# A change to a kernel

A Trainium2 kernel in raw Bass. Each change is traced through the code before it is run; then its result is given, and at the end why.

## The inputs

From the reference program:

~~~python
D_MODEL = 1024
BATCH = 1
SEQ = 256
DEPTH = 1
CHUNK = 64
D_CONV = D_MODEL
CONV_WIDTH = 31
D_SGU = D_MODEL
SGU_BLOCK = 128
SGU_GROUPS = 8
SGU_GROUP_DIM = D_SGU // SGU_GROUPS
D_IN = 2 * D_CONV + 2 * D_SGU + 2 * D_MODEL
SPLITS = (D_CONV, 2 * D_CONV, 2 * D_CONV + 2 * D_SGU, 2 * D_CONV + 2 * D_SGU + D_MODEL)
N_EXPERTS = 32
TOP_K = 4
D_EXPERT = D_MODEL
SWIGLU_LIMIT = 7.0
SWIGLU_ALPHA = 1.702
MOE_BLOCK = 128
LN_EPS = 1e-5
DEEPNORM_ALPHA = float((2 * DEPTH) ** 0.25)
DEEPNORM_BETA = float((8 * DEPTH) ** -0.25)
RET_WIDTH = D_MODEL
RET_HEADS = 8
RET_HEAD_DIM = RET_WIDTH // RET_HEADS
RET_CHUNK = 128
ROPE_BASE = 10000.0
LRU_WIDTH = D_MODEL
LRU_BLOCKS = 8
LRU_BLOCK_DIM = LRU_WIDTH // LRU_BLOCKS
LRU_C = 8.0
CONV_WIDTH_2 = 4
MIX_WIDTH = RET_WIDTH + LRU_WIDTH
IN_SPLITS = (RET_WIDTH, 2 * RET_WIDTH, 3 * RET_WIDTH, 4 * RET_WIDTH, 4 * RET_WIDTH + LRU_WIDTH)
IN_WIDTH = 4 * RET_WIDTH + 2 * LRU_WIDTH
NORM_EPS = 1e-6
DEPTH_3 = 2
N_MIXERS = 2
def setup_inputs(seed=0):
    out = dict(first_inputs(seed))
    for name, value in second_inputs(seed + 1).items():
        if name != "x":
            out[name + "_2"] = value
    for name, value in third_inputs(seed + 2).items():
        if name != "x":
            out[name + "_3"] = value
    return out
def setup_inputs(seed=0):
    import zlib
    import numpy as np
    out = dict(_drawn_inputs(seed))
    spreads = {}
    factors = {'b_in': 6.262,
     'conv_b': 8.0,
     'ln_a_g': 7.749,
     'ln_a_b': 8.0,
     'b_a': 8.0,
     'ln_v_g': 8.0,
     'ln_v_b': 8.0,
     'b_s': 4.489,
     'b_b': 8.0,
     'b_out': 3.607,
     'b_router': 7.708,
     'b_gu': 5.667,
     'b_dn': 8.0,
     'conv_b_2': 2.85,
     'gate_a_b_2': 33.825,
     'gate_x_b_2': 8.0,
     'gla_norm_3': 5.39,
     'gla_head_gain_3': 37.019,
     's5_norm_3': 48.888,
     's5_lam_re_3': 64.0,
     's5_lam_im_3': 32.232,
     's5_log_dt_3': 32.832,
     's5_b_re_3': 45.808,
     's5_b_im_3': 45.088,
     's5_c_re_3': 44.368,
     's5_c_im_3': 45.592,
     's5_b_glu_3': 59.282,
     'final_norm_3': 30.79}
    for name, (base, spread) in spreads.items():
        noise = np.random.default_rng([zlib.crc32(name.encode()), seed]).standard_normal(out[name].shape)
        drawn = base * np.exp(spread * noise) if base else spread * noise
        out[name] = __import__('jax').numpy.asarray(drawn.astype(out[name].dtype))
    for name, factor in factors.items():
        out[name] = (out[name] * factor).astype(out[name].dtype)
    return out
~~~

## The kernel

This version passes the check below. Parts that the changes do not touch are left out, as marked.

~~~python
from contextlib import ExitStack
import numpy as np
import concourse.bass as bass
from concourse import mybir
F32 = mybir.dt.float32
I32 = mybir.dt.int32
U32 = mybir.dt.uint32
ALU = mybir.AluOpType
ACT = mybir.ActivationFunctionType
P = 128
T = 256
TT = T // P
D = 1024
KT = D // P
CH = 512
RING = 6
NV = 2
ROW = TT * D
CONV1, CONV2 = 31, 4
NE, TOPK = 32, 4
BLK = 64
XBLK = 32
XMAX = (T - BLK) // XBLK
ALPHA = float(2 ** 0.25)
# ... lines 25 to 33 left out
C_ID, C_TRI, C_SLOT = 0, 128, 256
C_E = C_SLOT + 4 * P
C_T = C_E + NE
# ... lines 37 to 41 left out
def constants():
# ... lines 43 to 45 left out
    c[:, C_SLOT:C_SLOT + P] = np.arange(P) % BLK
    c[:, C_SLOT + P:C_SLOT + P + (XMAX + 1) * XBLK] = BLK + np.arange((XMAX + 1) * XBLK)
    c[:, C_E:C_E + NE] = np.arange(NE)
# ... lines 49 to 68 left out
def plan():
    units = []
    def add(name, kind, mat, cols, rows=1):
# ... lines 72 to 74 left out
    mod("sc1", 1)
    mod("sh1", 0)
# ... lines 77 to 89 left out
    mod("sc2", 4)
    mod("sh2", 3)
# ... lines 92 to 118 left out
TRANSPOSES = [("params", 2), ("ws", 2), ("h1", 4), ("yb", 4), ("conv", 4), ("ya", 4), ("m", 4), ("h2", 4),
              ("xn", 4), ("q", 4), ("k", 4), ("yr", 4), ("hg", 4), ("kend", 1), ("og", 8), ("hs", 4)]
MODS = {"sc1": (0, 1), "sh1": (1, 0), "g1": (2, 2), "sc2": (3, 4), "sh2": (4, 3), "g2": (5, 5)}
# ... lines 122 to 126 left out
def build(nc, A, out):
    units = plan()
    pre = sum(len(u[2]) for u in units[:[u[0] for u in units].index("moe")])
    assert pre % RING == 0
    UNIT, first_chunk, no, n = {}, {}, 0, 0
    for name, kind, chunks in units:
        if kind == "moe":
            n += 6 * NE
# ... lines 135 to 145 left out
    with ExitStack() as ctx:
# ... lines 147 to 150 left out
        W = sb("W", [P, RING, KT, CH])
        V = sb("V", [P, NV, D])
        BIG = sb("BIG", [P, 10 * ROW])
        X = sb("X", [P, TT, D])[:]
        K = sb("K", [P, C_N])
# ... lines 156 to 166 left out
        OW = sb("OW", [P, T])
        ONES, WGR = OW[:, 0:P], OW[:, P:T].rearrange("p (k r) -> p k r", k=KT)
        TAB2 = sb("TAB2", [P, D])
        MISC = sb("MISC", [P, 6 * P])
        LS = sb("LS", [P, 6, KT])
        DC4 = sb("DC4", [P, GLA_H, T // GLA_C])
        PS = ctx.enter_context(nc.psum_tensor("PS", [P, 8, CH], F32))
        def flat(i, n=1):
            return BIG[:, i * ROW:(i + n) * ROW]
# ... lines 176 to 179 left out
        def half(i, h):
            return BIG[:, i * ROW + h * D:i * ROW + (h + 1) * D]
        ident = K[:, C_ID:C_ID + P]
# ... lines 183 to 185 left out
        w_landed = [sem(f"w_landed{i}") for i in range(RING)]
# ... lines 187 to 193 left out
        def ev(name):
            if name not in S:
                S[name] = sem(name)
            return S[name]
        block = ctx.enter_context(nc.Block())
        n5 = UNIT["su0"][3]
        def slot_no(n):
            return n % RING if n < n5 else (n5 - 4 + (n - n5) % 4) % RING
        def load_count(n):
            if n < n5:
                return 16 * (n // RING + 1)
            return 16 * ((n5 - 1 - slot_no(n)) // RING + 1 + (n - n5) // 4 + 1)
# ... lines 206 to 228 left out
        def bt(v):
            return v.unsqueeze(1).to_broadcast([P, TT, v.shape[1]])
# ... lines 231 to 239 left out
        def layer_norm(dve, dst, src):
# ... lines 241 to 246 left out
            for t in range(TT):
                dve.tensor_scalar(dst[:, t, :], src[:, t, :], MV[:, t, 0:1], RS[:, t:t + 1],
                                  ALU.subtract, ALU.mult)
            dve.drain()
        def rms_norm(dve, dst, src, gain):
# ... lines 252 to 259 left out
            for t in range(TT):
                ins = dve.scalar_tensor_tensor(dst[:, t, :], src[:, t, :], RS[:, t:t + 1], gain, ALU.mult, ALU.mult)
# ... lines 262 to 266 left out
        def copy_columns(act, name, dst, kts=KT):
            per = kts // 4
            for b in range(TT * per):
                t, h = b // per, b % per
                act.wait_ge(tp_ready, TB[name] + b + 1)
# ... lines 272 to 277 stand in the diff
            sp.dma_start(X, A["x"][0].rearrange("(t p) d -> p t d", p=P)).then_inc(x_landed, 16)
            sp.wait_ge(param_landed, 16 * N_PARAM)
# ... lines 280 to 290 stand in the diff
                                    .then_inc(w_landed[j], 16)
# ... lines 292 to 303 stand in the diff
            sp.dma_start(out[0].rearrange("(t p) d -> p t d", p=P), X).then_inc(ev("result_stored"), 16)
            sp.wait_ge(ev("result_stored"), 16)
        HT, HT2, HN, AUX, CV, U, VV, GA, GB = 0, 1, 2, 3, 4, 5, 6, 7, 8
        WST = half(AUX, 0).rearrange("p (g i) -> p g i", g=8)
        CB = half(AUX, 1)[:, 0:KT * 32].rearrange("p (k m) -> p k m", k=KT)
        BM = TAB2[0:48, CH:CH + P]
        SPREAD = TAB2[:, 0:CH].rearrange("p (q m) -> p q m", q=4)
        MODROW = MISC[:].rearrange("p (j c) -> p j c", c=T)
        WSR = half(GB, 0).rearrange("p (g i) -> p g i", g=8)
        PVR = BIG[:, CV * ROW:CV * ROW + 5 * P].rearrange("p (a b) -> p a b", a=5)
        LDT = BIG[:, CV * ROW + 5 * P:CV * ROW + 5 * P + 2]
        MA, MB = half(9, 0), half(9, 1)
        H2, H2T, YOUT = row(0), col(1), row(2)
        BGU = BIG[0:2 * NE, 4 * ROW:4 * ROW + D]
        E5 = 5 * ROW
        XET = BIG[:, E5:E5 + 512].rearrange("p (k s) -> p k s", k=KT)
        ACTT = BIG[:, E5 + 512:E5 + 1024].rearrange("p (k s) -> p k s", k=KT)
        YE = BIG[:, E5 + 1024:E5 + 1536]
        G = BIG[:, E5 + 1536:E5 + 1664].rearrange("p (t s) -> p t s", t=TT)
        GW = BIG[:, E5 + 1664:E5 + 1920].rearrange("p (t s) -> p t s", t=TT)
# ... lines 324 to 330 stand in the diff
        YEX = BIG[:, 3 * ROW + 1024:3 * ROW + 1280]
        ZW = BIG[:, 3 * ROW + 1536:3 * ROW + 1664]
        E6 = 6 * ROW
        GT, SG, UP = (BIG[:, E6 + i * 512:E6 + (i + 1) * 512] for i in range(3))
        SC = BIG[:, E6 + 1536:E6 + 1792]
# ... lines 336 to 340 left out
        BDN = BIG[0:NE, 7 * ROW:7 * ROW + D]
        E7 = 7 * ROW + D
        def small(i, n=NE, tt=TT):
# ... lines 344 to 349 left out
        TABF = BIG[0:1, E7 + 768:E7 + 768 + 4 * NE].rearrange("p (a e) -> p a e", a=4)
        PWX = BIG[:, E7 + 960:E7 + 964].rearrange("p (a t) -> p a t", a=2)
        TABI = BIG[0:1, E7 + 896:E7 + 896 + 2 * NE].rearrange("p (a e) -> p a e", a=2).bitcast(I32)
        WMT = BIG[0:NE, 8 * ROW:8 * ROW + T].rearrange("p (t s) -> p t s", t=TT)
        XC, R2, I2, QT, GLC = col(8), col(9), col(1), col(1), col(7)
        XLC, Q2, K2, V2 = col(5), row(2), row(3), row(4)
        GW2 = BIG[:, 6 * ROW:7 * ROW].rearrange("p (a n o) -> p a n o", a=2, n=8)
        KT2, GR, O2, YRT = col(8), row(5), row(0), col(3)
        DEC = BIG[:, 6 * ROW:6 * ROW + 8 * 384].rearrange("p (h q) -> p h q", h=8)
        SCT = BIG[:, 6 * ROW + 3072:6 * ROW + 3072 + 768].rearrange("p (b q) -> p b q", b=2)
        GQ = BIG[:, ROW:ROW + D].rearrange("p (h t) -> p h t", h=4)
        GK = BIG[:, ROW + D:2 * ROW].rearrange("p (h t) -> p h t", h=4)
        GV = BIG[:, 2 * ROW:4 * ROW].rearrange("p (t d) -> p t d", t=TT)
        GZ = BIG[:, 4 * ROW:6 * ROW].rearrange("p (t d) -> p t d", t=TT)
# ... lines 364 to 367 left out
        KR = BIG[:, 8 * ROW:8 * ROW + 512]
        KD = BIG[:, 8 * ROW + 512:8 * ROW + D].rearrange("p (h s) -> p h s", h=4)
        ATT = half(8, 1).rearrange("p (t h c) -> p t h c", t=TT, h=4)
        GS = BIG[:, 9 * ROW:10 * ROW].rearrange("p (h e) -> p h e", h=4)
        OG = [flat(6), flat(7)]
        OGT = BIG[:, 2 * ROW:4 * ROW].rearrange("p (k t) -> p k t", t=T)
        MASK = MISC[:, 0:GLA_C].bitcast(I32)
# ... lines 375 to 377 left out
        RT = BIG[0:GLA_R, 7 * ROW:7 * ROW + T]
        U16, Z16, G16 = col(1, 2), col(3, 2), col(5, 2)
        BB = BIG[:, 7 * ROW:9 * ROW].rearrange("p (a g s i) -> p a g s i", a=2, g=S5_G, s=2)
        BRAW = W[:, slot_no(n5 - 5)].rearrange("p k n -> p (k n)").rearrange("p (a g i) -> p a g i", a=4, g=S5_G)
        CT = W[:, slot_no(n5 - 6)].rearrange("p k n -> p (k n)").rearrange("p (a g i) -> p a g i", a=4, g=S5_G)
        B9 = 9 * ROW
        TH2, RR2, LRE, LIM = (MISC[:, 4 * P + 64 * i:4 * P + 64 * i + 64] for i in range(4))
        BD = [a.rearrange("p (h a q s b i) -> p h a q s b i", h=2, a=2, q=2, s=2, b=2)
              for a in (K[:, C_SLOT:C_SLOT + 4 * P], MISC[:, 0:4 * P])]
# ... lines 387 to 393 left out
        halves = [BIG[:, 5 * ROW + i * 512:5 * ROW + (i + 1) * 512] for i in range(8)] + \
# ... lines 395 to 409 left out
        work = [BIG[:, 5 * ROW + i * 64:5 * ROW + (i + 1) * 64] for i in range(16)]
        TH, RR, CRE, CIM = work[14], work[15], work[6], work[7]
        @block.gpsimd
        def _(pool):
            for n, (name, off, length) in enumerate(VECTORS):
# ... lines 415 to 417 left out
                pool.dma_start(V[:, n % NV, 0:length], src[off:off + length].unsqueeze(0).to_broadcast([P, length])) \
                    .then_inc(v_landed[n % NV], 16)
                if name == "post1_b":
                    pool.wait_ge(ev("x1_ready"), 1)
                    for g in range(2):
                        pool.dma_start(BGU[g * NE:(g + 1) * NE], A["b_gu"][0][:, g * D:(g + 1) * D]) \
# ... lines 424 to 426 left out
                    pool.dma_start(BRT[:, 0, :], A["b_router"][0].unsqueeze(0).to_broadcast([P, NE])) \
                        .then_inc(ev("moe_small_landed"), 16)
                if name == "norm_in_g_2":
                    pool.wait_ge(ev("block1_done"), 1)
# ... lines 431 to 462 left out
        def _(pe):
# ... lines 464 to 489 left out
            def mod_rows(name):
# ... lines 491 to 494 left out
                for i in range(len(chunks)):
                    n = c0 + i
                    o = PS[:, 6 + j % 2, i * P:(i + 1) * P]
                    for q in range(4):
                        r = at * KT + 4 * i + q
                        pe.matmul(o[32 * q:32 * q + 32, :], ident[0:48, r:r + 32], BM, start=True, stop=False,
# ... lines 501 to 518 left out
            def turn(name, tiles):
                for b, bank in enumerate(tiles):
# ... lines 521 to 523 left out
                    for j, a in enumerate(bank):
                        r, c = a.shape
                        ins = pe.transpose(PS[0:c, 4 + n % 2, j * P:j * P + r], a, ident[0:r, 0:r])
# ... lines 527 to 530 left out
            def half_columns(name, h, src):
                for t in range(TT):
                    n = TB[name] + 2 * h + t
                    pe.wait_ge(tp_copied, n - 1)
                    for j in range(4):
                        ins = pe.transpose(PS[:, 4 + n % 2, j * P:(j + 1) * P], src[t][:, (4 * h + j) * P:(4 * h + j + 1) * P], ident)
# ... lines 537 to 542 left out
            turn("params", [[PVR[0:R_N0, 0, :], PVR[:, 1, :], PVR[0:120, 2, :], PVR[:, 3, :]], [PVR[0:80, 4, :]]])
            pe.wait_ge(ev("ws_landed"), 16)
            turn("ws", [[WSR[:, 4 * b + j, :] for j in range(4)] for b in range(2)])
            pe.wait_ge(ev("cond_ready"), 1)
            mod_rows("sc1")
# ... lines 548 to 554 stand in the diff
            hT = col(HT)
            lhs = lambda k: hT[:, k, :]
            for i in range(2):
                dense(f"ag{i}", lhs)
                dense(f"av{i}", lhs)
# ... lines 560 to 597 left out
            for i in range(2):
                dense(f"wo{i}", lhs)
            mod_rows("sc2")
            mod_rows("sh2")
            mod_spread("sc2")
# ... lines 603 to 609 stand in the diff
            for t in range(TT):
                for k in range(KT):
                    ins = pe.matmul(PS[:, 6, t * NE:(t + 1) * NE], H2T[:, k, t * P:(t + 1) * P], WR[:, k, :],
                                    start=k == 0, stop=k == KT - 1)
            ins.then_inc(ev("logits_done"), 1)
            pe.wait_ge(ev("sel_ready"), 1)
            pos = PS[:, 7, 0:3 * NE].rearrange("p (a e) -> p a e", a=3)
            pe.matmul(pos[:, 0, :], K[:, C_TRI:C_TRI + P], SEL[:, 0, :], start=True, stop=True)
            pe.matmul(pos[:, 1, :], K[:, C_TRI:C_TRI + P], SEL[:, 1, :], start=True, stop=False)
            pe.matmul(pos[:, 1, :], ONES, SEL[:, 0, :], start=False, stop=True)
            pe.matmul(pos[:, 2, :], ONES, SEL[:, 0, :], start=True, stop=False)
            pe.matmul(pos[:, 2, :], ONES, SEL[:, 1, :], start=False, stop=True)
# ... lines 622 to 632 stand in the diff
            hh = [slice(0, BLK), slice(BLK, 2 * BLK)]
            qq = [slice(XBLK * q, XBLK * (q + 1)) for q in range(4)]
            half_rows = [slice(g * NE, (g + 1) * NE) for g in range(2)]
            def gather_rows(e, first):
                pe.wait_ge(ev("g_ready"), e + 1)
                if not first:
                    pe.wait_ge(ev("sc_ready"), e)
                for t in range(TT):
                    for h in range(2):
                        ins = pe.matmul(PS[hh[h], 3, :], G[:, t, :], H2[:, t, h * CH:(h + 1) * CH],
                                        start=t == 0, stop=t == TT - 1, skip_group_check=True)
                ins.then_inc(ev("gathered"), 1)
            def turn_rows(e):
                pe.wait_ge(ev("xr_copied"), e + 1)
                for c in range(4):
                    ins = pe.transpose(PS[:, 3, c * P:(c + 1) * P], XR[:, c * P:(c + 1) * P], ident)
                ins.then_inc(ev("xr_turned"), 1)
            def turn_scatter(e):
                pe.wait_ge(ev("xet_ready"), e + 1)
                for t in range(TT):
                    ins = pe.transpose(PS[:, 3, t * P:(t + 1) * P], GW[:, t, :], ident)
                ins.then_inc(ev("scatter_turned"), 1)
# ... lines 655 to 660 stand in the diff
                        ins = pe.matmul(PS[qq[q], 3, 0:T], GX[:, t, :], H2[:, t, q * T:(q + 1) * T],
                                        start=t == 0, stop=t == TT - 1, skip_group_check=True)
                ins.then_inc(ev("x_gathered"), 1)
                for q in range(4):
                    for g in range(2):
                        pe.matmul(PS[qq[q], g, 0:T], SELB[half_rows[g], 0:XBLK], BGU[half_rows[g], q * T:(q + 1) * T],
                                  start=True, stop=False, skip_group_check=True)
                pe.wait_ge(ev("x_xr_copied"), x + 1)
                for c in range(2):
                    pe.transpose(PS[:, 3, c * P:(c + 1) * P], XRX[:, c * P:(c + 1) * P], ident)
                for t in range(TT):
                    ins = pe.transpose(PS[:, 3, T + t * P:T + (t + 1) * P], GWX[:, t, :], ident)
# ... lines 673 to 689 stand in the diff
                    if k % 4 == 0:
                        landed(e, 4 + k // 4)
# ... lines 692 to 697 stand in the diff
                for t in range(TT):
# ... lines 699 to 704 stand in the diff
                hi = pe.value_load(TABI[0:1, 1, bass.ds(e, 1)], min_val=0, max_val=64)
                with pe.If(hi - lo > 0):
# ... lines 707 to 718 stand in the diff
                    for g in range(2):
                        for h in range(2):
                            ins = pe.matmul(PS[hh[h], g, :], XET[:, k, :], gu_w(k)[:, g * D + h * CH:g * D + (h + 1) * CH],
                                            start=False, stop=k == KT - 1, skip_group_check=True)
                        if k == KT - 1 and g == 0:
                            ins.then_inc(ev("gate_done"), 1)
# ... lines 725 to 730 stand in the diff
                for c in range(4):
                    ins = pe.transpose(PS[:, 2, c * P:(c + 1) * P], ACTV[:, c * P:(c + 1) * P], ident)
                    if c == 0:
                        ins.then_inc(chunk_done, 1)
# ... lines 735 to 740 stand in the diff
                        landed(e, 4 + k // 4)
                    for h in range(2):
                        ins = pe.matmul(PS[hh[h], 2, :], ACTT[:, k, :], dn_w(k)[:, h * CH:(h + 1) * CH],
                                        start=k == 0, stop=k == KT - 1, skip_group_check=True)
                    if k == 3:
                        ins.then_inc(chunk_done, 1)
                ins.then_inc(ev("down_done"), 1)
                if not last:
# ... lines 749 to 751 left out
                for t in range(TT):
                    for q in (0, 2, 1, 3):
                        r = hh[q // 2]
                        ins = pe.matmul(PS[:, 4 + q, t * T:(t + 1) * T], SC[r, t * P:(t + 1) * P],
                                        YE[r, (q % 2) * T:(q % 2 + 1) * T], start=False, stop=False, skip_group_check=True)
# ... lines 757 to 764 stand in the diff
            expert(NE - 1, True)
            pe.wait_ge(ev("xn_ready"), 1)
            rows_to_columns("xn", [row(2)[:, 0], row(2)[:, 1]])
            columns_ready("xn")
            for n_ in ("xl0", "xl1", "gl0", "gl1", "q20", "q21"):
# ... lines 770 to 859 left out
            def turn_head(h):
                pe.wait_ge(ev("og_ready"), h + 1)
                for t in range(TT):
                    n = TB["og"] + 2 * h + t
                    pe.wait_ge(tp_copied, n - 1)
                    for j in range(4):
                        ins = pe.transpose(PS[:, 4 + n % 2, j * P:(j + 1) * P],
                                           OG[t][:, h * GLA_DV + j * P:h * GLA_DV + (j + 1) * P], ident)
# ... lines 868 to 897 left out
            def turn_b(ct):
# ... lines 899 to 903 left out
                for h in range(2):
                    for a in range(2):
                        ins = pe.transpose(PS[:, 4, (2 * h + a) * P:(2 * h + a + 1) * P],
                                           BD[ct % 2][:, h, a].rearrange("p q s b i -> p (q s b i)"), ident)
# ... lines 908 to 987 left out
        def _(act):
            def half_copies(name, h, dst):
                for t in range(TT):
                    n = TB[name] + 2 * h + t
                    act.wait_ge(tp_ready, n + 1)
                    act.activation(dst[:, 4 * h:4 * h + 4, t * P:(t + 1) * P],
                                   PS[:, 4 + n % 2, :].rearrange("p (k t) -> p k t", k=4), ACT.Copy).then_inc(tp_copied, 1)
            def param(dst, src):
                act.dma_start(dst, src).then_inc(param_landed, 16)
# ... lines 997 to 1018 left out
            def unit_act(name, dst, func, **kw):
                wait_unit(act, name)
                free_unit(act.activation(dst, unit_ps(name), func, **kw), name)
# ... lines 1022 to 1044 left out
            copy_mod("sc1")
            copy_mod("sh1")
            copy_columns(act, "h1", col(HT))
# ... lines 1048 to 1083 left out
            copy_mod("sc2")
            act_std(act)
            copy_mod("sh2")
# ... lines 1087 to 1089 left out
            free_unit(act.activation(mod_view(MA), mod_ps("g2"), ACT.Copy), "g2")
            copy_columns(act, "h2", H2T)
            act.wait_ge(ev("neg_max"), 1)
            for t in range(TT):
                ins = act.activation(E4[:, t, :], V8[:, t, 0:4], ACT.Exp, bias=NM[:, t:t + 1], accum_out=ES[:, t:t + 1])
# ... lines 1095 to 1101 stand in the diff
            def extra_block(x):
                act.wait_ge(ev("x_gathered"), x + 1)
                act.activation(XRX, PS[:, 3, 0:T], ACT.Copy).then_inc(ev("x_xr_copied"), 1)
                act.wait_ge(ev("x_gate_clipped"), x + 1)
                act.activation(SG[:, 0:T], GT[:, 0:T], ACT.Sigmoid, scale=1.702).then_inc(ev("x_sig"), 1)
# ... lines 1107 to 1112 left out
            def extras(e):
                lo = act.value_load(TABI[0:1, 0, bass.ds(e, 1)], min_val=0, max_val=64)
                hi = act.value_load(TABI[0:1, 1, bass.ds(e, 1)], min_val=0, max_val=64)
                with act.If(hi - lo > 0):
# ... lines 1117 to 1125 stand in the diff
                act.activation(ACTT.rearrange("p (h c) s -> p c h s", h=2),
                               PS[:, 2, :].rearrange("p (c h s) -> p c h s", c=4, h=2), ACT.Copy).then_inc(ev("actt_copied"), 1)
# ... lines 1128 to 1138 stand in the diff
            act.drain()
            act.activation(LS[:, 1], LS[:, 0], ACT.Ln, bias=1.0).then_inc(ev("lam_ln"), 1)
            act_std(act)
            copy_columns(act, "xn", col(HT))
            def quarter(name):
# ... lines 1144 to 1151 left out
            for g in range(8):
                act.wait_ge(ev("gates_done"), g + 1)
                for j in range(2):
                    n_ = 2 * (g % 4) + j
                    dst = (R2 if g < 4 else I2)[:, n_, :]
                    ins = act.activation(dst, PS[:, 6 + g % 2, j * T:(j + 1) * T], ACT.Sigmoid,
# ... lines 1158 to 1179 left out
            act.sem_inc(ev("v_ready"), 1)
# ... lines 1181 to 1303 left out
            def spread_c(ct):
# ... lines 1305 to 1307 left out
                act.activation(DSK[ct % 2], ident, ACT.Identity, scale=PC[:, 4, 64 + ct:65 + ct]).then_inc(ev("s5_ctw"), 1)
# ... lines 1309 to 1336 left out
            act.sem_inc(ev("s5_gelu"), 1)
# ... lines 1338 to 1345 left out
        def _(dve):
            def rows_from(name, dst, vec, j):
                wait_unit(dve, name)
                free_unit(dve.tensor_tensor(dst[:, :, j * CH:(j + 1) * CH], unit_ps(name),
# ... lines 1350 to 1352 left out
            dve.memset(ONES, 1.0)
            dve.wait_ge(const_landed, 16)
            for q in range(4):
                dve.tensor_copy(SPREAD[:, q, :], ident[:, 32 * q:32 * q + 1].to_broadcast([P, P]))
            dve.drain()
            dve.wait_ge(param_landed, 16 * N_PARAM)
            dve.tensor_copy(PVR[0:64, 4, :].rearrange("p (b q) -> p b q", b=2),
                            LDT[0:64].unsqueeze(2).to_broadcast([64, 2, 64])).then_inc(ev("log_dt_ready"), 1)
            dve.wait_ge(ev("silu_c_ready"), 1)
            dve.tensor_copy(CB, pcol(R_C, 8).unsqueeze(2).to_broadcast([P, KT, 32])).then_inc(ev("cond_ready"), 1)
# ... lines 1363 to 1365 left out
            h1 = row(HN)
            layer_norm(dve, h1, X)
            def modulate(dst, src, sc_name, sh_name, done):
                wait_mod(dve, sc_name)
                for t in range(TT):
                    for i in range(2):
                        ins = dve.scalar_tensor_tensor(mod_view(dst[:, t])[:, :, i], mod_ps(sc_name)[:, :, i], 1.0,
                                                       mod_view(src[:, t])[:, :, i], ALU.add, ALU.mult)
                free_unit(ins, sc_name)
                dve.drain()
                wait_mod(dve, sh_name)
                for t in range(TT):
                    ins = dve.tensor_tensor(mod_view(dst[:, t]), mod_view(dst[:, t]), mod_ps(sh_name), ALU.add)
# ... lines 1379 to 1385 stand in the diff
                    for side, lag in step:
                        for k in range(4 * side, 4 * side + 4):
                            r = P + (CONV1 - 1 - lag) * KT + k
                            if lag == 0:
# ... lines 1390 to 1396 left out
            dve.wait_ge(tp_ready, TB["h1"] + 4)
# ... lines 1398 to 1411 left out
            def branch(n, j, vec):
                rows_from(raw[2 * n + j][0], row(raw[2 * n + j][1]), vec, j)
                dve.drain()
                if j == 1:
                    dve.sem_inc(v_used, 1)
                    dve.sem_inc(ev("branch_raw"), 1)
            def gain_bias(dst, gname, bname, done):
                vec = vector(dve, gname)
                used(dve.tensor_tensor(dst, dst, bt(vec), ALU.mult))
                dve.drain()
                vec = vector(dve, bname)
                used(dve.tensor_tensor(dst, dst, bt(vec), ALU.add))
                dve.drain()
                if done is not None:
                    dve.sem_inc(done, 1)
# ... lines 1427 to 1458 left out
            dve.sem_inc(ev("yb_ready"), 1)
# ... lines 1460 to 1483 left out
            dve.sem_inc(v_used, 1)
# ... lines 1485 to 1492 left out
                dve.scalar_tensor_tensor(X[:, 0], X[:, 0], ALPHA, y[:, 0], ALU.mult, ALU.add)
                dve.scalar_tensor_tensor(X[:, 1], X[:, 1], ALPHA, y[:, 1], ALU.mult, ALU.add)
                dve.drain()
            residual(cvr)
# ... lines 1497 to 1503 stand in the diff
            dve.tensor_tensor(LG, PS[:, 6, 0:2 * NE].rearrange("p (t e) -> p t e", t=TT),
                              BRT[:, 0:1, :].to_broadcast([P, TT, NE]), ALU.add)
            dve.drain()
            for t in range(TT):
# ... lines 1508 to 1520 left out
            iota_e = K[:, C_E:C_E + NE]
# ... lines 1522 to 1531 left out
                    for t in range(TT):
                        dve.scalar_tensor_tensor(WM[:, t, :], OH[:, t, :], E4[:, t, j:j + 1], WM[:, t, :], ALU.mult, ALU.add)
                    dve.drain()
            dve.sem_inc(ev("sel_ready"), 1)
            dve.wait_ge(ev("pos_done"), 1)
# ... lines 1537 to 1555 stand in the diff
                dve.drain()
                n = g.shape[2]
                wide = io.unsqueeze(1).to_broadcast([P, P // n, n])
                for t in range(TT):
                    dve.tensor_scalar(g[:, t, :], io, pw[:, 0, t:t + 1], None, ALU.is_equal)
                    ins = dve.tensor_scalar(gw[:, t, :].rearrange("p (c s) -> p c s", s=n), wide,
                                            pw[:, 0, t:t + 1], pw[:, 1, t:t + 1], ALU.is_equal, ALU.mult)
                ins.then_inc(done, 1)
            def one_hot_extra(e, j):
                one_hot(e, K[:, bass.ds(j * XBLK + (C_SLOT + P), XBLK)] if not isinstance(j, int) else
# ... lines 1566 to 1579 stand in the diff
                dve.wait_ge(up, n)
                dve.tensor_scalar(UP[:, w], PS[:, 1, w], -7.0, 7.0, ALU.max, ALU.min)
# ... lines 1582 to 1595 stand in the diff
                hi = dve.value_load(TABI[0:1, 1, bass.ds(e, 1)], min_val=0, max_val=64)
                with dve.If(hi - lo > 0):
# ... lines 1598 to 1607 stand in the diff
                dve.drain()
                dve.wait_ge(ev("scattered"), e + 1)
# ... lines 1610 to 1615 stand in the diff
            with dve.Fori(0, NE - 1) as e:
                expert(e, False)
            expert(NE - 1, True)
            dve.wait_ge(unit_free[UNIT["g2"][0] % 2], UNIT["g2"][0] // 2 + 1)
            for t in range(TT):
                dve.tensor_tensor(YOUT[:, t, :].rearrange("p (q n) -> p q n", q=4), PS[:, 4:8, t * T:(t + 1) * T],
                                  MA.rearrange("p (q n) -> p q n", q=4), ALU.mult)
            dve.drain()
            residual(YOUT)
# ... lines 1625 to 1631 stand in the diff
            dve.wait_ge(ev("lam_ln"), 1)
            dve.tensor_scalar(LS[:, 2], LS[:, 0], 1.0, -1.0, ALU.add, ALU.add)
            dve.tensor_tensor(LS[:, 1], LS[:, 1], LS[:, 0], ALU.mult)
            dve.drain()
            dve.tensor_scalar(LS[:, 3], LS[:, 2], 0.0, None, ALU.is_equal)
# ... lines 1637 to 1665 left out
            def rotary(name, dst, i):
                wait_unit(dve, name)
                for t in range(TT):
                    x = unit_ps(name)[:, t, :].rearrange("p (h d) -> p h d", h=4)
                    d = dst[:, t, i * CH:(i + 1) * CH].rearrange("p (h d) -> p h d", h=4)
                    tm = V2[:, t, :].rearrange("p (a h d) -> p a h d", a=4, h=4)
                    cos = ROT[:, t, 0:64].unsqueeze(1).to_broadcast([P, 4, 64])
                    sin = ROT[:, t, 64:128].unsqueeze(1).to_broadcast([P, 4, 64])
# ... lines 1674 to 1680 left out
                    dve.tensor_tensor(d[:, :, 0:64], tm[:, 0], tm[:, 1], ALU.subtract)
# ... lines 1682 to 1685 left out
            dve.sem_inc(ev("q_ready"), 1)
# ... lines 1687 to 1692 left out
            dve.sem_inc(ev("k_ready"), 1)
# ... lines 1694 to 1722 left out
            for j in range(16):
                o = O2[:, j % 2, (j // 2) * P:(j // 2 + 1) * P]
                dve.tensor_scalar(o, o, HMV[:, j, 0:1], HRS[:, j:j + 1], ALU.subtract, ALU.mult)
# ... lines 1726 to 1738 left out
            dve.sem_inc(ev("hg_ready"), 1)
# ... lines 1740 to 1745 left out
            dve.scalar_tensor_tensor(LA, LA, 0.0, BC, ALU.min, ALU.subtract)
# ... lines 1747 to 1752 left out
            for h in range(GLA_H):
                b = BC[:, h, :].rearrange("p (n c) -> p n c", c=GLA_C)
                ins = dve.tensor_tensor(LA[:, h, :].rearrange("p (n c) -> p n c", c=GLA_C),
                                        b[:, :, GLA_C - 1:GLA_C].to_broadcast([P, 4, GLA_C]), b, ALU.subtract)
# ... lines 1757 to 1770 left out
            for c in (ca, cb):
                dve.copy_predicated(att8[c, :, c], MASK[c].unsqueeze(1).to_broadcast([GLA_C, 8, GLA_C]), raw8[c, :, c])
# ... lines 1773 to 1820 left out
            dve.tensor_scalar(TH, TH, MAGIC, None, ALU.subtract)
            dve.drain()
            dve.tensor_tensor(TH, xt, TH, ALU.subtract).then_inc(ev("turns_ready"), 1)
# ... lines 1824 to 1835 left out
            dve.tensor_scalar(TH2, TH2, MAGIC, None, ALU.subtract)
# ... lines 1837 to 1841 left out
            dve.tensor_tensor(TH2, t2_, TH2, ALU.subtract)
            dve.copy_predicated(ex, mk.bitcast(I32), po)
# ... lines 1844 to 1866 left out
            dve.tensor_tensor(CIM, CIM, a_, ALU.subtract)
# ... lines 1868 to 1872 left out
            def over_inputs(a):
                return a.unsqueeze(2).to_broadcast([P, S5_G, S5_I])
# ... lines 1875 to 1883 left out
            dve.tensor_tensor(b0, b0, t2, ALU.subtract)
            dve.scalar_tensor_tensor(b1, b1, -1.0, t1, ALU.mult, ALU.subtract)
# ... lines 1886 to 1892 left out
            dve.tensor_tensor(l1, l1, t2, ALU.subtract)
# ... lines 1894 to 1899 left out
            dve.tensor_tensor(CT[:, 2], CT[:, 2], t1, ALU.subtract)
            dve.tensor_tensor(CT[:, 3], CT[:, 3], t2, ALU.add)
            dve.drain()
            dve.sem_inc(ev("coef_ready"), 1)
# ... lines 1904 to 1908 left out
            dve.sem_inc(ev("hs_ready"), 1)
            def turn_back(ct):
# ... lines 1911 to 1923 left out
                dve.tensor_tensor(JC, JC, IS, ALU.subtract)
                dve.drain()
            def angles(ct):
                dve.wait_ge(ev("s5_rounded"), ct + 1)
                for q in range(PAIRS):
                    ins = dve.scalar_tensor_tensor(ANG[:, q, :], iota_n, TH2[:, ct * PAIRS + q:ct * PAIRS + q + 1],
                                                   RND[:, q, :], ALU.mult, ALU.subtract)
# ... lines 1931 to 1934 left out
            for ct in range(S5_CT):
# ... lines 1936 to 1938 left out
                for q in range(PAIRS):
                    r_ = RR2[:, ct * PAIRS + q:ct * PAIRS + q + 1].to_broadcast([P, S5_N])
# ... lines 1941 to 1953 left out
                dve.tensor_tensor(PA[b], PA[b], SB[b], ALU.subtract)
# ... lines 1955 to 1968 left out
            dve.sem_inc(ev("result_ready"), 1)
# ... lines 1970 to 1993 left out
~~~

## The check

Each version is built for the chip and then run in the instruction-level simulator with its race detector on. The run must end, and the outputs must be finite and agree with the reference within bounds. A version can fail by a data race, a semaphore race, a deadlock, NaN or inf, wrong values, a read of memory that it has not written, or a refusal by the build. The simulator fills memory that was never written with NaN and refuses most reads of bytes that still belong to an earlier tile.

## Change 1, to the kernel above

~~~diff
--- before.py
+++ after.py
@@ -272,6 +272,7 @@
                 act.activation(dst[:, 4 * h:4 * h + 4, t * P:(t + 1) * P],
                                PS[:, 4 + (TB[name] + b) % 2, :].rearrange("p (k t) -> p k t", k=4),
                                ACT.Copy).then_inc(tp_copied, 1)
+        TABX = MISC[0:1, 2 * P:2 * P + 6 * NE].rearrange("p (j e) -> p j e", j=6).bitcast(I32)
         @block.sync
         def _(sp):
             sp.dma_start(K[:], A["k_const"]).then_inc(const_landed, 16)
@@ -280,11 +281,17 @@
             sp.wait_ge(ev("ws_landed"), 16)
             for name, kind, chunks in units:
                 if kind == "moe":
-                    with sp.Fori(0, NE) as e:
+                    def x_freed(e, j):
+                        return sp.value_load(TABX[0:1, j, bass.ds(e, 1)] if not isinstance(e, int) else TABX[0:1, j, e:e + 1],
+                                             min_val=1, max_val=6 * 64 + 6)
+                    def load_expert(e, previous):
                         gu = A["w_gu"][0, bass.ds(e, 1)].rearrange("e (k p) n -> p (e k) n", p=P)
                         dn = A["w_dn"][0, bass.ds(e, 1)].rearrange("e (k p) n -> p (e k) n", p=P)
+                        freed = [] if previous is None else [x_freed(previous, j) for j in range(6)]
                         for j in range(6):
                             sp.wait_ge(chunk_done, e * 6 + (pre + j - RING + 1))
+                            if previous is not None:
+                                sp.wait_ge(ev("x_chunk_done"), freed[j])
                             flat_w = W[:, j].rearrange("p k n -> p (k n)")
                             if j < 4:
                                 sp.dma_start(flat_w.rearrange("p (a n) -> p a n", a=2), gu[:, 2 * j:2 * j + 2, :]) \
@@ -292,12 +299,19 @@
                             else:
                                 sp.dma_start(flat_w.rearrange("p (a n) -> p a n", a=4), dn[:, 4 * (j - 4):4 * (j - 3), :]) \
                                     .then_inc(w_landed[j], 16)
+                    load_expert(0, None)
+                    sp.wait_ge(ev("table_ready"), 1)
+                    with sp.Fori(1, NE) as e:
+                        load_expert(e, e - 1)
+                    after_moe = [x_freed(NE - 1, j) for j in range(6)]
                     continue
                 c0 = UNIT[name][3]
                 for i, (mat, r, c) in enumerate(chunks):
                     n = c0 + i
                     if n >= RING:
                         sp.wait_ge(chunk_done, n - (RING if n < n5 else 4) + 1)
+                    if 0 <= n - (pre + 6 * NE) < RING:
+                        sp.wait_ge(ev("x_chunk_done"), after_moe[n - (pre + 6 * NE)])
                     sp.dma_start(slot(n), mats[mat][r:r + D, c:c + CH].rearrange("(k p) n -> p k n", p=P)) \
                         .then_inc(w_landed[slot_no(n)], 16)
             sp.wait_ge(ev("result_ready"), 1)
@@ -324,7 +338,7 @@
         SELB = BIG[0:2 * NE, E5 + 1920:E5 + 1920 + BLK]
         XR, ACTV = BIG[:, ROW:ROW + 512], BIG[:, ROW + 1024:ROW + 1536]
         XRX, XETX = BIG[:, ROW + 512:ROW + 768], BIG[:, ROW + 768:ROW + 1024].rearrange("p (k s) -> p k s", k=KT)
-        SCX = BIG[:, ROW + 1536:ROW + 1792]
+        SCX, ACTVX = BIG[:, ROW + 1536:ROW + 1792], BIG[:, ROW + 1792:2 * ROW]
         GX = BIG[:, 3 * ROW:3 * ROW + 64].rearrange("p (t s) -> p t s", t=TT)
         GWX = BIG[:, 3 * ROW + 128:3 * ROW + 384].rearrange("p (t s) -> p t s", t=TT)
         ACTTX = BIG[:, 3 * ROW + 512:3 * ROW + 768].rearrange("p (k s) -> p k s", k=KT)
@@ -548,7 +562,7 @@
             mod_rows("sh1")
             mod_spread("sc1")
             mod_spread("sh1")
-            pe.wait_ge(ev("h1_ready"), 1)
+            pe.wait_ge(ev("h_ready"), 1)
             h1 = row(HN)
             rows_to_columns("h1", [h1[:, 0], h1[:, 1]])
             columns_ready("h1")
@@ -603,7 +617,7 @@
             mod_rows("g2")
             mod_spread("sh2")
             mod_spread("g2")
-            pe.wait_ge(ev("h2_ready"), 1)
+            pe.wait_ge(ev("h_ready"), 2)
             rows_to_columns("h2", [H2[:, 0], H2[:, 1]])
             columns_ready("h2")
             pe.wait_ge(ev("moe_small_landed"), 80)
@@ -622,11 +636,9 @@
             for t in range(TT):
                 ins = pe.transpose(PS[0:NE, 7, P + t * P:P + (t + 1) * P], WM[:, t, :], ident)
             ins.then_inc(ev("pos_done"), 1)
-            pe.wait_ge(ev("wmt_ready"), 1)
-            pe.wait_ge(ev("table_ready"), 1)
-            for q in range(4):
+            def zero_sum(q):
                 pe.matmul(PS[:, 4 + q, :], ZW, H2[:, 0, 0:CH], start=True, stop=False, skip_group_check=True)
-            for q in range(4):
+            def bias_sum(q):
                 for t in range(TT):
                     pe.matmul(PS[:, 4 + q, t * T:(t + 1) * T], WMT[:, t, :], BDN[:, q * T:(q + 1) * T],
                               start=False, stop=False, skip_group_check=True)
@@ -655,6 +667,7 @@
             def landed(e, j):
                 pe.wait_ge(w_landed[j], e * 16 + 16 * (pre // RING + 1))
             def extra_block(x, e):
+                pe.wait_ge(ev("act_ready"), e + 1)
                 pe.wait_ge(ev("x_g_ready"), e + x + 1)
                 for t in range(TT):
                     for q in range(4):
@@ -673,17 +686,19 @@
                 ins.then_inc(ev("x_xr_turned"), 1)
                 pe.wait_ge(ev("x_xet_ready"), x + 1)
                 for k in range(KT):
-                    if k % 2 == 0:
-                        landed(e, k // 2)
                     for g in range(2):
                         for q in range(4):
                             ins = pe.matmul(PS[qq[q], g, 0:T], XETX[:, k, :], gu_w(k)[:, g * D + q * T:g * D + (q + 1) * T],
                                             start=False, stop=k == KT - 1, skip_group_check=True)
                         if k == KT - 1:
                             ins.then_inc(ev("x_up_done" if g else "x_gate_done"), 1)
+                    if k % 2 == 1 and k < KT - 1:
+                        ins.then_inc(ev("x_chunk_done"), 1)
                 pe.wait_ge(ev("x_act_ready"), x + 1)
                 for c in range(2):
-                    ins = pe.transpose(PS[:, 2, c * P:(c + 1) * P], ACTV[:, c * P:(c + 1) * P], ident)
+                    ins = pe.transpose(PS[:, 2, c * P:(c + 1) * P], ACTVX[:, c * P:(c + 1) * P], ident)
+                    if c == 0:
+                        ins.then_inc(ev("x_chunk_done"), 1)
                 ins.then_inc(ev("x_act_turned"), 1)
                 pe.wait_ge(ev("x_actt_copied"), x + 1)
                 for k in range(KT):
@@ -692,6 +707,8 @@
                     for q in range(4):
                         ins = pe.matmul(PS[qq[q], 2, T:2 * T], ACTTX[:, k, :], dn_w(k)[:, q * T:(q + 1) * T],
                                         start=k == 0, stop=k == KT - 1, skip_group_check=True)
+                    if k == 3:
+                        ins.then_inc(ev("x_chunk_done"), 1)
                 ins.then_inc(ev("x_down_done"), 1)
                 pe.wait_ge(ev("x_scx_copied"), x + 1)
                 pe.wait_ge(ev("x_ye_copied"), x + 1)
@@ -699,6 +716,8 @@
                     for q in range(4):
                         ins = pe.matmul(PS[:, 4 + q, t * T:(t + 1) * T], SCX[qq[q], t * P:(t + 1) * P], YEX[qq[q], :],
                                         start=False, stop=False, skip_group_check=True)
+                        if t == 0 and q == 0:
+                            ins.then_inc(ev("x_chunk_done"), 1)
                 ins.then_inc(ev("x_scattered"), 1)
             def extras(e):
                 lo = pe.value_load(TABI[0:1, 0, bass.ds(e, 1)], min_val=0, max_val=64)
@@ -707,12 +726,13 @@
                     with pe.Fori(lo, hi) as x:
                         pe.wait_ge(ev("sc_ready"), e + 1)
                         extra_block(x, e)
-            def expert(e, last):
-                extras(e)
+            def gate_bias(e):
+                pe.wait_ge(ev("selb_ready"), e + 1)
                 for h in range(2):
                     for g in range(2):
                         pe.matmul(PS[hh[h], g, :], SELB[half_rows[g], :], BGU[half_rows[g], h * CH:(h + 1) * CH],
                                   start=True, stop=False, skip_group_check=True)
+            def expert(e, last):
                 for k in range(KT):
                     if k % 2 == 0:
                         landed(e, k // 2)
@@ -725,6 +745,7 @@
                     if k % 2 == 1 and k < KT - 1:
                         ins.then_inc(chunk_done, 1)
                 ins.then_inc(ev("up_done"), 1)
+                extras(e)
                 if not last:
                     gather_rows(e + 1, False)
                 pe.wait_ge(ev("act_ready"), e + 1)
@@ -735,6 +756,7 @@
                 ins.then_inc(ev("act_turned"), 1)
                 if not last:
                     turn_rows(e + 1)
+                    gate_bias(e + 1)
                 pe.wait_ge(ev("actt_copied"), e + 1)
                 for k in range(KT):
                     if k % 4 == 0:
@@ -757,8 +779,17 @@
                         if t == 0 and q == 0:
                             ins.then_inc(chunk_done, 1)
                 ins.then_inc(ev("scattered"), 1)
+            for q in range(3):
+                zero_sum(q)
             gather_rows(0, True)
+            pe.wait_ge(ev("wmt_ready"), 1)
+            for q in range(3):
+                bias_sum(q)
             turn_rows(0)
+            pe.wait_ge(ev("table_ready"), 1)
+            zero_sum(3)
+            bias_sum(3)
+            gate_bias(0)
             turn_scatter(0)
             with pe.Fori(0, NE - 1) as e:
                 expert(e, False)
@@ -1095,7 +1126,6 @@
             ins.then_inc(ev("exp_ready"), 1)
             act.wait_ge(ev("pos_done"), 1)
             act.activation(WMT, PS[0:NE, 7, P:P + T].rearrange("p (t s) -> p t s", t=TT), ACT.Copy).then_inc(ev("wmt_ready"), 1)
-            act.wait_ge(ev("table_ready"), 1)
             def copy_rows(e):
                 act.wait_ge(ev("gathered"), e + 1)
                 act.activation(XR, PS[:, 3, :], ACT.Copy).then_inc(ev("xr_copied"), 1)
@@ -1117,9 +1147,9 @@
                     with act.Fori(lo, hi) as x:
                         extra_block(x)
             def expert(e, last):
-                extras(e)
                 act.wait_ge(ev("gate_clipped"), e + 1)
                 act.activation(SG, GT, ACT.Sigmoid, scale=1.702).then_inc(ev("sig_gate"), 1)
+                extras(e)
                 if not last:
                     copy_rows(e + 1)
                 act.wait_ge(ev("act_turned"), e + 1)
@@ -1128,11 +1158,12 @@
                 act.wait_ge(ev("down_done"), e + 1)
                 act.activation(YE, PS[:, 2, :], ACT.Copy).then_inc(ev("ye_copied"), 1)
             copy_rows(0)
+            act.wait_ge(ev("table_ready"), 1)
             with act.Fori(0, NE - 1) as e:
                 expert(e, False)
             expert(NE - 1, True)
             act_std(act)
-            act.wait_ge(ev("lam_in"), 1)
+            act.wait_ge(ev("block1_done"), 1)
             act.activation(LS[:, 0], pcol(R_LAM, 8), ACT.Abs)
             act.drain()
             act.activation(LS[:, 0], LS[:, 0], ACT.Exp, scale=-1.0)
@@ -1379,7 +1410,7 @@
                 free_unit(ins, sh_name)
                 dve.drain()
                 dve.sem_inc(done, 1)
-            modulate(h1, h1, "sc1", "sh1", ev("h1_ready"))
+            modulate(h1, h1, "sc1", "sh1", ev("h_ready"))
             ya, sg, cv = col(HN), col(U), col(CV)
             def conv(steps):
                 for step in steps:
@@ -1497,7 +1528,7 @@
             layer_norm(dve, X, X)
             gain_bias(X, "post1_g", "post1_b", ev("x1_ready"))
             layer_norm(dve, H2, X)
-            modulate(H2, H2, "sc2", "sh2", ev("h2_ready"))
+            modulate(H2, H2, "sc2", "sh2", ev("h_ready"))
             dve.memset(ZW, 0.0)
             dve.wait_ge(ev("moe_small_landed"), 80)
             dve.wait_ge(ev("logits_done"), 1)
@@ -1537,19 +1568,9 @@
             dve.wait_ge(ev("wmt_ready"), 1)
             pos = PS[:, 7, 0:3 * NE].rearrange("p (a e) -> p a e", a=3)
             dve.scalar_tensor_tensor(POS, pos[:, 0:2, :], 1.0, SEL, ALU.add, ALU.mult)
-            cnt, nx = pos[0:1, 2, :], TABF[:, 0, :]
-            dve.tensor_scalar(nx, cnt, float(BLK), None, ALU.is_gt)
             dve.drain()
             dve.tensor_scalar_add(POS, POS, -1.0)
-            for j in range(1, XMAX):
-                dve.scalar_tensor_tensor(nx, cnt, float(BLK + j * XBLK), nx, ALU.is_gt, ALU.add)
-                dve.drain()
-            dve.tensor_tensor_scan(TABF[:, 1, :], ONES[0:1, 0:NE], nx, 0.0, ALU.mult, ALU.add)
-            dve.drain()
-            dve.tensor_tensor(TABI[:, 0, :], TABF[:, 1, :], nx, ALU.subtract)
-            dve.tensor_copy(TABI[:, 1, :], TABF[:, 1, :])
-            dve.drain()
-            dve.sem_inc(ev("table_ready"), 1)
+            dve.drain()
             def one_hot(e, io, pw, g, gw, done):
                 dve.tensor_copy(pw[:, 0, :], POS[:, :, bass.ds(e, 1)].rearrange("p t e -> p (t e)"))
                 dve.tensor_copy(pw[:, 1, :], WM[:, :, bass.ds(e, 1)].rearrange("p t e -> p (t e)"))
@@ -1566,14 +1587,15 @@
                         K[:, C_SLOT + P + j * XBLK:C_SLOT + P + (j + 1) * XBLK], PWX, GX, GWX, ev("x_g_ready"))
             def columns_of(e):
                 dve.tensor_copy(SELB[0:NE], ident[0:NE, bass.ds(e, 1)].to_broadcast([NE, BLK]))
-                dve.tensor_copy(SELB[NE:2 * NE], ident[NE:2 * NE, bass.ds(e + NE, 1)].to_broadcast([NE, BLK]))
+                dve.tensor_copy(SELB[NE:2 * NE], ident[NE:2 * NE, bass.ds(e + NE, 1)].to_broadcast([NE, BLK])) \
+                    .then_inc(ev("selb_ready"), 1)
                 dve.wait_ge(ev("xr_turned"), e + 1)
                 dve.tensor_copy(XET.rearrange("p (h c) s -> p c h s", h=2),
                                 PS[:, 3, :].rearrange("p (c h s) -> p c h s", c=4, h=2)).then_inc(ev("xet_ready"), 1)
             def scatter_of(e):
                 dve.wait_ge(ev("scatter_turned"), e + 1)
                 dve.tensor_copy(SC, PS[:, 3, 0:T]).then_inc(ev("sc_ready"), 1)
-            def swiglu(gate, clipped, sig, up, n, ready, width):
+            def swiglu(gate, clipped, sig, up, n, ready, width, dst):
                 w = slice(0, width)
                 dve.wait_ge(gate, n)
                 dve.tensor_scalar(GT[:, w], PS[:, 0, w], 7.0, None, ALU.min).then_inc(clipped, 1)
@@ -1582,14 +1604,16 @@
                 dve.wait_ge(sig, n)
                 dve.tensor_tensor(GT[:, w], GT[:, w], SG[:, w], ALU.mult)
                 dve.drain()
-                dve.scalar_tensor_tensor(ACTV[:, w], UP[:, w], 1.0, GT[:, w], ALU.add, ALU.mult).then_inc(ready, 1)
+                dve.scalar_tensor_tensor(dst, UP[:, w], 1.0, GT[:, w], ALU.add, ALU.mult).then_inc(ready, 1)
             def extra_block(x, e, j):
                 dve.wait_ge(ev("x_xr_turned"), x + 1)
                 dve.tensor_copy(XETX.rearrange("p (q c) s -> p c q s", c=2),
                                 PS[:, 3, 0:T].rearrange("p (c q s) -> p c q s", c=2, q=4)).then_inc(ev("x_xet_ready"), 1)
                 dve.tensor_copy(SCX, PS[:, 3, T:2 * T]).then_inc(ev("x_scx_copied"), 1)
-                swiglu(ev("x_gate_done"), ev("x_gate_clipped"), ev("x_sig"), ev("x_up_done"), x + 1, ev("x_act_ready"), T)
+                swiglu(ev("x_gate_done"), ev("x_gate_clipped"), ev("x_sig"), ev("x_up_done"), x + 1, ev("x_act_ready"), T,
+                       ACTVX)
                 one_hot_extra(e, j)
+                dve.drain()
                 dve.wait_ge(ev("x_scattered"), x + 1)
             def extras(e):
                 lo = dve.value_load(TABI[0:1, 0, bass.ds(e, 1)], min_val=0, max_val=64)
@@ -1598,10 +1622,11 @@
                     with dve.Fori(lo, hi) as x:
                         extra_block(x, e, nc.s_assert_within(x - lo + 1, 1, XMAX))
             def expert(e, last):
-                extras(e)
                 if not last:
                     one_hot(e + 1, K[:, C_SLOT:C_SLOT + BLK], PW, G, GW, ev("g_ready"))
-                swiglu(ev("gate_done"), ev("gate_clipped"), ev("sig_gate"), ev("up_done"), e + 1, ev("act_ready"), CH)
+                swiglu(ev("gate_done"), ev("gate_clipped"), ev("sig_gate"), ev("up_done"), e + 1, ev("act_ready"), CH,
+                       ACTV)
+                extras(e)
                 if not last:
                     columns_of(e + 1)
                     one_hot_extra(e + 1, 0)
@@ -1610,6 +1635,21 @@
                 if not last:
                     scatter_of(e + 1)
             one_hot(0, K[:, C_SLOT:C_SLOT + BLK], PW, G, GW, ev("g_ready"))
+            cnt, nx = pos[0:1, 2, :], TABF[:, 0, :]
+            dve.tensor_scalar(nx, cnt, float(BLK), None, ALU.is_gt)
+            dve.drain()
+            for j in range(1, XMAX):
+                dve.scalar_tensor_tensor(nx, cnt, float(BLK + j * XBLK), nx, ALU.is_gt, ALU.add)
+                dve.drain()
+            dve.tensor_tensor_scan(TABF[:, 1, :], ONES[0:1, 0:NE], nx, 0.0, ALU.mult, ALU.add)
+            dve.drain()
+            dve.tensor_tensor(TABI[:, 0, :], TABF[:, 1, :], nx, ALU.subtract)
+            dve.tensor_copy(TABI[:, 1, :], TABF[:, 1, :])
+            for j in range(6):
+                dve.tensor_scalar(TABX[:, j, :], TABF[:, 1, :], 6.0, float(j + 1), ALU.mult, ALU.add)
+            dve.drain()
+            dve.sem_inc(ev("x_chunk_done"), 6)
+            dve.sem_inc(ev("table_ready"), 1)
             columns_of(0)
             one_hot_extra(0, 0)
             scatter_of(0)
@@ -1625,7 +1665,6 @@
             layer_norm(dve, X, X)
             gain_bias(X, "post2_g", "post2_b", None)
             dve.sem_inc(ev("block1_done"), 1)
-            dve.sem_inc(ev("lam_in"), 1)
             used(rms_norm(dve, row(2), X, vector(dve, "norm_in_g_2")))
             dve.drain()
             dve.sem_inc(ev("xn_ready"), 1)
~~~

### Trace

1. The hunks, in order.
 - `TABX`: int32 view of `MISC[0:1, 256:448]`, 6 × 32.
 - SP: `load_expert`, peeled for e = 0, `Fori(1, NE)`, added waits on `x_chunk_done`, six `after_moe` registers.
 - `ACTVX` at `ROW+1792:2*ROW`.
 - PE: `h1_ready`/`h2_ready` become `h_ready` 1 and 2.
 - PE: `zero_sum`, `bias_sum` split by bank 4..7.
 - PE `extra_block`: waits `act_ready`, loses its gate/up `landed`, gains six `x_chunk_done` increments, transposes `ACTVX`.
 - PE `expert`: `extras(e)` after `up_done`; `gate_bias` split off, behind `selb_ready`.
 - PE prologue reordered.
 - ACT: `table_ready` wait later; `extras` after the sigmoid; `lam_in` becomes `block1_done`.
 - DVE: table built after `one_hot(0)`, `TABX` written, `x_chunk_done` +6; `swiglu` gets `dst`; `extras` after the main swiglu; a drain added.

2. Chunk counting. With c(e) the inclusive count of extra blocks, `TABX[j,e] = 6*c(e) + j + 1`. DVE starts the semaphore at 6. Each block adds one after k = 1, 3, 5, one at the first `ACTVX` transpose (after k = 7), one at down k = 3, one at the first scatter. For c(0) = 2, chunk 0 waits for 13: 6 + 6 after the first block, and 13 arrives after k = 1 of the second, the last reader of slot 0. Chunk 5 waits for 18, the first scatter, issued after down k = 7. The Trainium skill says matmuls complete in program order, so the increment covers every k of its chunk. With c(0) = 0 the thresholds are 1..6, met by the seed. For a middle expert without extras, the threshold 6c+6 is met once earlier blocks end. The last: `after_moe` uses e = 31 for n - (pre+192) in 0..5, and `assert pre % RING == 0` makes that offset the slot. The main pass remains covered by `chunk_done`.

3. Can two incrementers of `x_chunk_done` be confused? DVE does `dve.sem_inc(ev("x_chunk_done"), 6)` and only then `table_ready`. PE waits `table_ready` before any extra, and SP waits it before its first such wait. The seed precedes every PE increment and every wait. The single-engine sequences `h_ready` (1, 2) and `block1_done` (1) are monotone too.

4. Does SP read `TABX` before it is written? `load_expert(0, None)` makes no `x_freed`; `sp.wait_ge(ev("table_ready"), 1)` follows; DVE drains after the six writes. The operand is 32 int32 on partition 0, from fp32 `TABF`, as `TABI` is. The bound 6*64+6 = 390 covers c ≤ 64, the same bound as `TABI`.

5. Does `TABX` overwrite live `MISC`? `MODROW` covers it. The printed PE order ends `mod_spread("g2")` before `h_ready` 2, and DVE reaches the table after `sel_ready`/`pos_done`, later on PE; any modulation rows are spent by then. `MASK` takes the first columns, `TH2` starts at 512, and `BD` covers 0:512 in the last mixer. `TH2` and `BD` come after later weight units, which SP loads after its `after_moe` reads. A left-out writer of `MISC[0, 256:448]` directly after `block1_done` would not be ordered with the `after_moe` reads; no printed line is one, so this remains a small doubt.

6. Prologue banks. `zero_sum(0..2)` write banks 4, 5, 6 right after the pos transposes. Bank 6 held logits; DVE read them into `LG` before `sel_ready`, which PE waited for. Banks 4 and 5 held the h2 transposes; `columns_ready("h2")` precedes. Its body is left out, though PE goes on to read `H2T`. Bank 7 is still read by ACT for `WMT` and by DVE for `cnt`; `zero_sum(3)` sits behind `table_ready`, after both. `bias_sum` waits `wmt_ready`. `ZW` was memset before `sel_ready`. Each bank's start=True matmul precedes its accumulations.

7. Prologue liveness. DVE: `one_hot(0)` gives `g_ready` 1. PE gathers, ACT `copy_rows(0)` gives `xr_copied` 1, PE `turn_rows(0)`. DVE needs nothing from these for the table. Then `columns_of(0)` posts `selb_ready` 1 before waiting `xr_turned` 1, already issued; PE does `gate_bias(0)`, then `turn_scatter(0)` waits `xet_ready` 1, then DVE `scatter_of(0)`. There is no cycle. `XR` lies over old `H2T`, whose PE reads end before `pos_done`.

8. Loop liveness at e = 0 with one extra. PE: gate/up, `up_done` 1, then extras waits `sc_ready` 1 and `act_ready` 1. DVE: `one_hot(1)`, swiglu, `act_ready` 1, then extras; ACT: sigmoid, then extras. All three enter in the same place. `x_g_ready` wait e+x+1 = 1 is met by `one_hot_extra(0,0)`. At a middle expert, e initial calls beyond the first plus x block calls give e+1+x, as required. After extras PE gathers row block 1 (`g_ready` 2 posted earlier), transposes, `turn_rows(1)`, then `gate_bias(1)` on `selb_ready` 2, posted by `columns_of(1)` before its `xr_turned` wait. At e = 31 the `not last` parts vanish on all three engines.

9. PSUM in the moved extras. Banks 0 and 1: main sums are read by DVE, and `act_ready` e+1 follows those reads before PE restarts the banks with start=True. `gate_bias(e+1)` comes after `x_act_ready` and `act_ready`. Bank 2: the previous down result is gone by the time scatter (behind YE) ran; the extra's reads end by `x_ye_copied`, ahead of the main transposes. Bank 3: `x_scx_copied` and `x_xet_ready` are waited before `gather_rows(e+1)`.

10. Shared SBUF. Does extra swiglu overwrite `GT`/`UP` while the main one reads them? The DVE path first waits `x_xr_turned`, which PE posts only after `act_ready` e+1, so the main operation is complete. `SG` is rewritten by ACT after `x_gate_clipped`, later still on DVE. `ACTV` must survive the extra block until its transposes: `ACTVX` is separate, 256 floats in the dead upper part of `H2T`, after `SCX` ends at 1792. `SELB` is rewritten for e+1 only after `extras(e)` and its `x_scattered` wait; without extras, `up_done` e+1 shows `gate_bias(e)` finished.

11. G and GW: `one_hot(e+1)` runs before swiglu(e), but `scatter_of(e)` waited `scatter_turned` e+1, after the gather and both GW transposes. GX/GWX are rewritten after `x_xr_turned`, covering both reads.

12. Removed waits. The gate/up `landed` in extras is replaced by the main pass's own `landed(e, 0..3)` earlier on PE; the down `landed(e, 4 + k // 4)` stays. SP cannot refill a slot under extras by step 2, nor can it deadlock, since chunks 4 and 5 of expert e are issued before any load of e+1. POS still has drains on both sides of `tensor_scalar_add`.

13. No fault found. The riskiest new access is the reload of weight slots while extras still read them; `sp.wait_ge(ev("x_chunk_done"), freed[j])`, with the seed 6, closes it. The residual doubt is an unseen `MISC` writer. The forecast is a pass.

Verdict before the run: it passes the check (chance of passing: 82 in 100).

### Result

The version passed the check. It also gave the right result on a Trainium2 chip.

## Why change 1 passed

A near version failed with a data race:

~~~text
RaceCondition: Single-core race (core 0)
WRITE(BIG) without proper synchronization with prior op READ(BIG) which is DVE instruction #505, but this WRITE is only synchronized with DVE instructions through #503.
Prior Instruction I-6419 : DVE TensorScalarPtr out=[dt.float32@BIG_set+6272:[[20480, 128], [1, 128]]] in=[dt.float32@K_set:R[DVE_tmp_6417][[1056, 128], [0, 4], [1, 32]], dt.float32@BIG_set+16320:[[20480, 128], [1, 1]], dt.float32@BIG_set+16322:[[20480, 128], [1, 1]]] op0=AluOpType.is_equal reverse0=False op1=AluOpType.mult reverse1=False apply_transpose=False is_tensor_scalar_addr=False is_scalar_tensor_tensor=False is_tensor_tensor_scan=False negate_second_output=False 
[cut]
~~~

From that version to this one:

~~~diff
--- before.py
+++ after.py
@@ -1614,4 +1614,5 @@
                        ACTVX)
                 one_hot_extra(e, j)
+                dve.drain()
                 dve.wait_ge(ev("x_scattered"), x + 1)
             def extras(e):
~~~

The easiest break is `PWX`, which holds a position and a weight for each of the two values of t. In `extra_block`, `one_hot_extra(e, j)` ends with `dve.tensor_scalar` instructions that read `pw`. The near version's message names one: its output starts at `BIG` 6272 = 3*2048+128 (`GWX`), its scalars lie at 16320 and 16322, which are `PWX` for t = 0 (`E7 + 960`).

After the last extra block DVE goes on to `columns_of(e + 1)` and `one_hot_extra(e + 1, 0)`, whose first `dve.tensor_copy` calls rewrite `PWX`. Between the last one-hot and that rewrite stand the copies of `columns_of` and waits on PE but no drain, and neither `x_scattered` nor `xr_turned` depends on that last one-hot. The writer is cut from the message; this copy is the likely one. Another trip of the loop would meet the drain inside `swiglu` first.

The added `dve.drain()` orders those reads before the write. In the old kernel `extras(e)` came first in DVE's `expert`, so the drains of `one_hot` and `swiglu` lay between; moving it later removed them from that path.

The rule comes from the message: a write must be synchronized with an earlier read of the same bytes. That it holds for two instructions of one engine rests on the writer being this DVE copy, since the message does not show the writer's engine. The Trainium skill measures the implicit drain as insufficient for a read-after-write, and does not settle this write-after-read. The near version on a chip: not run.

The trace in hindsight. The forecast was right. Steps 2, 9 and 10 closed the slot reloads, the PSUM banks and the shared SBUF buffers that step 10 names. The recount agrees: 6*2+1 = 13 and 6*2+6 = 18 for c(0) = 2, and 6*64+6 = 390.

The trace missed the point where the near version broke. Step 1 noted only "a drain added", step 11 followed `G`, `GW`, `GX` and `GWX` but not `PWX`, and step 13 ranked the weight slots riskiest.

Step 5's doubt about an unseen `MISC` writer and step 6's reliance on the left-out body of `columns_ready` met no fault in this run.

To carry over. When a block is moved within one DVE stream, list the drains that used to lie between its last reads of a reused scratch buffer and the next write of it, down to the path where the loop ends. Here waits on PE did not order DVE's own earlier read of `PWX`.
